# A change to a kernel

A Trainium2 kernel in Tile for eight cores. Each change is traced through the code before it is run; then its result is given, and at the end why.

## The inputs

From the reference program:

~~~python
D_MODEL = 1024
BATCH = 1
SEQ = 1024
DEPTH = 1
HEAD_DIM = 64
BLOCK = 128
NEG_INF = -1e30
A_HEADS = 8
A_KV_HEADS = 2
A_WINDOW = 128
B_HEADS = 8
B_PATTERNS = ((128, 1), (512, 4), (2048, 16))
C_HEADS = 8
IDX_HEADS = 4
IDX_DIM = 64
TOPK_MAX = 256
D_HEADS = 8
N_BRANCH = 4
BRANCH_WIDTH = 8 * HEAD_DIM
N_ALIBI_HEADS = A_HEADS + B_HEADS + C_HEADS
D_FF = 2816
CONV_WIDTH = 3
LN_EPS = 1e-5
DEEPNORM_ALPHA = (2 * DEPTH) ** 0.25
DEEPNORM_BETA = (8 * DEPTH) ** -0.25
IN_SPLIT_SIZES = (
    A_HEADS * HEAD_DIM, A_KV_HEADS * HEAD_DIM, A_KV_HEADS * HEAD_DIM,
    B_HEADS * HEAD_DIM, B_HEADS * HEAD_DIM, B_HEADS * HEAD_DIM,
    C_HEADS * HEAD_DIM, HEAD_DIM, HEAD_DIM, IDX_HEADS * IDX_DIM, IDX_DIM, IDX_HEADS,
    D_HEADS * HEAD_DIM, D_HEADS * HEAD_DIM, D_HEADS * HEAD_DIM, D_HEADS,
)
IN_WIDTH = sum(IN_SPLIT_SIZES)
kernel_name = "hybrid_gated_parallel_mixer_deepnorm"
_drawn_inputs = setup_float32
def setup_float32(seed: int = 0) -> dict:
    key = jax.random.key(0)
    ks = jax.random.split(key, 17)
    nrm = lambda k, shape, scale: jax.random.normal(k, shape, jnp.float32) * scale
    return {
        "x": nrm(ks[0], (BATCH, SEQ, D_MODEL), 1.0),
        "w_in": nrm(ks[1], (DEPTH, D_MODEL, IN_WIDTH), D_MODEL ** -0.5),
        "b_forget": jnp.linspace(1.0, 6.0, D_HEADS, dtype=jnp.float32)[None] + nrm(ks[2], (DEPTH, D_HEADS), 0.1),
        "sinks": nrm(ks[3], (DEPTH, A_HEADS), 0.5),
        "w_branch": nrm(ks[4], (DEPTH, N_BRANCH, BRANCH_WIDTH, D_MODEL), BRANCH_WIDTH ** -0.5),
        "w_gate": nrm(ks[5], (DEPTH, D_MODEL, N_BRANCH * D_MODEL), D_MODEL ** -0.5),
        "b_gate": nrm(ks[6], (DEPTH, N_BRANCH * D_MODEL), 0.1),
        "w_out": nrm(ks[7], (DEPTH, D_MODEL, D_MODEL), DEEPNORM_BETA * D_MODEL ** -0.5),
        "ln1_g": 1.0 + nrm(ks[8], (DEPTH, D_MODEL), 0.02),
        "ln1_b": nrm(ks[9], (DEPTH, D_MODEL), 0.02),
        "w_up": nrm(ks[10], (DEPTH, D_MODEL, D_FF), D_MODEL ** -0.5),
        "w_ffn_gate": nrm(ks[11], (DEPTH, D_MODEL, D_FF), D_MODEL ** -0.5),
        "conv_w": nrm(ks[12], (DEPTH, CONV_WIDTH, D_FF), CONV_WIDTH ** -0.5),
        "conv_b": nrm(ks[13], (DEPTH, D_FF), 0.02),
        "w_down": nrm(ks[14], (DEPTH, D_FF, D_MODEL), DEEPNORM_BETA * D_FF ** -0.5),
        "ln2_g": 1.0 + nrm(ks[15], (DEPTH, D_MODEL), 0.02),
        "ln2_b": nrm(ks[16], (DEPTH, D_MODEL), 0.02),
    }
def setup_float32(seed=0):
    import zlib
    import numpy as np
    out = dict(_drawn_inputs(seed))
    spreads = {}
    factors = {'sinks': 6.62,
     'b_gate': 7.101,
     'ln1_g': 2.854,
     'ln1_b': 2.708,
     'conv_b': 8.0,
     'ln2_g': 2.863,
     'ln2_b': 2.858}
    for name, (base, spread) in spreads.items():
        noise = np.random.default_rng([zlib.crc32(name.encode()), seed]).standard_normal(out[name].shape)
        drawn = base * np.exp(spread * noise) if base else spread * noise
        out[name] = jnp.asarray(drawn.astype(out[name].dtype))
    for name, factor in factors.items():
        out[name] = (out[name] * factor).astype(out[name].dtype)
    return out
def setup_inputs():
    return {k: jnp.asarray(v).astype(jnp.bfloat16) for k, v in setup_float32(0).items()}
~~~

## The kernel

This version passes the check below. Parts that the changes do not touch are left out, as marked.

~~~python
from contextlib import ExitStack
import numpy as np
import ml_dtypes
import concourse.bass as bass
from concourse import mybir
from concourse.kernels.custom_comms import mesh
BF = mybir.dt.bfloat16
F32 = mybir.dt.float32
ACT = mybir.ActivationFunctionType
ALU = mybir.AluOpType
AX = mybir.AxisListType
G8 = [list(range(8))]
NEG = -1.0e30
ALPHA = 2.0 ** 0.25
LN_EPS = 1e-5
TOPK = 256
OFF = dict(aq=0, ak=512, av=640, bq=768, bk=1280, bv=1792, cq=2304, ck=2816, cv=2880,
           ciq=2944, cik=3200, ciw=3264, dq=3268, dk=3780, dv=4292, df=4804)
NBIS = 18
def input_shard_spec():
    return {}
def _split3(a):
    a = np.asarray(a, np.float32)
    h = a.astype(ml_dtypes.bfloat16)
    r = a - h.astype(np.float32)
    m = r.astype(ml_dtypes.bfloat16)
    r = r - m.astype(np.float32)
    return h, m, r.astype(ml_dtypes.bfloat16)
# ... lines 29 to 32 left out
    ident = np.eye(128, dtype=np.float32).astype(bf)
    causal = np.where(j <= p, 0.0, NEG).astype(bf)
# ... lines 35 to 50 left out
    def augq(slope, rows):
        sl = [np.full(len(rows), float(v), np.float32) for v in _split3(slope)]
        qs = [v.astype(np.float32) for v in _split3(-(np.float32(slope) * rows.astype(np.float32)))]
        return np.stack(sl + sl + qs).astype(bf)
# ... lines 55 to 61 left out
    return dict(ident=ident, masks=masks, augk=augk, qab=qab, qc=qc,
                tri=np.concatenate([tri, st8, pw], axis=1), qpos=qpos)
def kernel(tc, ins, outs):
    nc = tc.nc
    sy, act, dve, pe, pool = nc.sync, nc.scalar, nc.vector, nc.tensor, nc.gpsimd
    C = {k: nc.inline_tensor(np.ascontiguousarray(v), name="cst_" + k) for k, v in _consts().items()}
# ... lines 68 to 72 left out
    KB = 1024
    with tc.sbuf_pool(name="cp", bufs=1) as cp, tc.sbuf_pool(name="wp", bufs=1) as wp, \
         tc.psum_pool(name="ps", bufs=1) as ps, \
         tc.tile_pool(name="dp", bufs=1, space=bass.MemoryType.DRAM) as dp, ExitStack() as est:
        ap_cm = tc.sbuf_pool(name="ap", bufs=1)
        ap = ap_cm.__enter__()
        def S_tile(name):
            return ps.tile([128, 1024], F32, tag="S", bufs=2, name=name)
        def T_tile(name, dt=BF):
            return ps.tile([128, 1024 if dt == BF else 512], dt, tag="T", bufs=2, name=name)
        def M_tile(name):
            return ps.tile([128, 512], F32, tag="M", bufs=1, name=name)
        def O_tile(name):
            return ps.tile([128, 8, 64], F32, tag="O", bufs=1, name=name)
        R1, R2, R3 = 0, 45 * KB, 89 * KB
        R4, R6 = R2 + 24 * KB, 137 * KB
        ident_t = cp.tile([128, 128], BF, name="ident")
        ident = ident_t[:]
        sy.dma_start(out=ident, in_=C["ident"][:])
        xo = cp.tile([128, 1024], BF, name="xo")
        sy.dma_start(out=xo[:], in_=x[bass.ds(spid * 128, 128), :])
        wK = wp.tile([128, 8, 452], BF, name="wK", offset=R1)
        def load_wk(o, n):
            sy.dma_start(out=wK[:, :, o:o + n], in_=w_in[:, 2816 + o:2816 + o + n].rearrange("(k p) c -> p k c", p=128))
        load_wk(0, 128)
        load_wk(384, 68)
        qpos = cp.tile([128, 1], F32, name="qpos")
        sy.dma_start(out=qpos[:], in_=C["qpos"][bass.ds(spid, 1)].rearrange("o p i -> (o p) i"))
        tri = cp.tile([128, 136 + NBIS + 1], F32, name="tri")
        sy.dma_start(out=tri[:], in_=C["tri"][:])
        xr = [wp.tile([128, 1024], BF, name="xr%d" % b, offset=R3 + 2048 * b) for b in range(8)]
        for b in range(8):
            for h in range(2):
                sy.dma_start(out=xr[b][:, 512 * h:512 * h + 512], in_=x[b * 128:(b + 1) * 128, 512 * h:512 * h + 512])
        wH = wp.tile([128, 8, 584], BF, name="wH", offset=R1 + 7232 + 8192)
        def load_head(j, nm):
            o = OFF[nm] + ((spid // 4) * 64 if nm in ("ak", "av") else spid * 64)
            sy.dma_start(out=wH[:, :, j * 64:(j + 1) * 64], in_=w_in[:, bass.ds(o, 64)].rearrange("(k p) c -> p k c", p=128))
        HCOL = ["bq", "bk", "dq", "dk", "aq", "ak", "av", "bv", "dv"]
        for nm in ("bq", "bk"):
            load_head(HCOL.index(nm), nm)
        for o in (128, 256):
            load_wk(o, 128)
        for nm in ("bv", "dv", "av"):
            load_head(HCOL.index(nm), nm)
        sy.dma_start(out=wH[:, :, 576:577], in_=w_in[:, bass.ds(OFF["df"] + spid, 1)].rearrange("(k p) c -> p k c", p=128))
        qkT = {nm: ap.tile([73, 1024], BF, name="T" + nm) for nm in ("bq", "bk", "dq", "dk", "aq", "ak")}
        qcT = wp.tile([73, 8, 128], BF, name="qcT", offset=R4)
        ckT = wp.tile([73, 1024], BF, name="ckT", offset=R4 + 2048)
        ciqT = ap.tile([128, 4, 128], BF, name="ciqT")
        masks = cp.tile([128, 256 + 1024], BF, name="masks")
        maskA, causal, maskB = masks[:, 0:256], masks[:, 128:256], masks[:, 256:1280]
        sy.dma_start(out=masks[:], in_=C["masks"][:])
        sk0 = cp.tile([128, 2], BF, name="sk0")
        sy.dma_start(out=sk0[:, 0:1], in_=ins["sinks"][0:1, bass.ds(spid, 1)].to_broadcast([128, 1]))
        sy.dma_start(out=sk0[:, 1:2], in_=ins["b_forget"][0:1, bass.ds(spid, 1)].to_broadcast([128, 1]))
        for i, nm in ((1, "b"), (0, "a")):
            sy.dma_start(out=qkT[nm + "k"][64:73, :], in_=C["augk"][:])
            sy.dma_start(out=qkT[nm + "q"][64:73, :], in_=C["qab"][bass.ds(spid, 1), :, i, :].rearrange("o a q -> (o a) q"))
        for nm in ("dq", "dk", "aq", "ak"):
            load_head(HCOL.index(nm), nm)
        wQ = wp.tile([128, 8, 512], BF, name="wQ", offset=R1 + 7232)
# ... lines 135 to 137 left out
        sy.dma_start(out=qcT[64:73, :, :], in_=C["qc"][bass.ds(spid, 1)].rearrange("o a h q -> (o a) h q"))
        sy.dma_start(out=ckT[64:73, :], in_=C["augk"][:])
        vr = cp.tile([128, 128], BF, name="vr")
        vr2 = cp.tile([8, 128], BF, name="vr2")
        dve.memset(vr[0:32, :], 0.0)
        sy.dma_start(out=vr[0:4, :], in_=ins["b_gate"][0, bass.ds(spid * 512, 512)].rearrange("(t p) -> t p", p=128))
        sy.dma_start(out=vr[32:98, :], in_=ins["conv_w"][0].rearrange("j (t p) -> (j t) p", p=128))
        sy.dma_start(out=vr[98:120, :], in_=ins["conv_b"][0].rearrange("(t p) -> t p", p=128))
        sy.dma_start(out=vr[120:128, :], in_=ins["ln1_g"][0].rearrange("(t p) -> t p", p=128))
        sy.dma_start(out=vr2[:], in_=ins["ln1_b"][0].rearrange("(t p) -> t p", p=128))
        dve.memset(qkT["dq"][64:73, :], 1.0)
        sk = cp.tile([128, 3], F32, name="sk")
        dve.tensor_copy(out=sk[:, 0:2], in_=sk0[:])
        dve.tensor_scalar(out=sk[:, 2:3], in0=sk[:, 0:1], scalar1=-1.0, scalar2=None, op0=ALU.mult)
        zer = cp.tile([128, 1], BF, name="zer")
        dve.memset(zer[:], 0.0)
        gt = ap.tile([128, 32, 128], BF, name="gt")
        vecs = cp.tile([128, 136], F32, name="vecs")
        bg2 = cp.tile([128, 4], F32, name="bg2")
        cw, cb = vecs[:, 32:98], vecs[:, 98:120]
        g1, b1 = vecs[:, 120:128], vecs[:, 128:136]
        wg = wp.tile([128, 8, 512], BF, name="wg", offset=R2 + 8 * KB)
        gs = wp.tile([128, 8, 4, 128], BF, name="gs", offset=R2 + 16 * KB)
# ... lines 161 to 163 left out
        def gate(u):
            j, half = u // 2, u % 2
            m = M_tile("gm")
            for k in range(8):
                pe.matmul(m[:].rearrange("p (r q) -> p r q", r=4), lhsT=wg[:, k, j * 128:j * 128 + 128], rhs=xT[:, 4 * half:4 * half + 4, k, :],
                          start=(k == 0), stop=(k == 7))
            act.activation(gs[:, 4 * half:4 * half + 4, j, :], m[:].rearrange("p (r q) -> p r q", r=4), ACT.Tanh,
                           scale=0.5, bias=bg2[:, j:j + 1])
        xoT = ap.tile([128, 8, 128], BF, name="xoT")
# ... lines 173 to 176 left out
        mine = ap.tile([128, 192], BF, name="mine")
        rec = wp.tile([128, 8, 192], BF, name="rec", offset=R4 + 4096)
        kc = M_tile("kc")
        for half, o in ((0, 0), (1, 384)):
# ... lines 181 to 187 left out
        xT = wp.tile([128, 8, 8, 128], BF, name="xT", offset=R1 + 7232 + 8192 + 9344)
        def x_transpose(b):
            t = T_tile("tx")
            for k in range(8):
                pe.transpose(t[:, k * 128:(k + 1) * 128], xr[b][:, k * 128:(k + 1) * 128], ident)
            o = xT[:, b, :, :].rearrange("p k q -> p (k q)")
            if b % 2 == 0:
                dve.tensor_copy(out=o, in_=t[:])
            else:
                act.copy(o, t[:])
        for b in range(8):
            x_transpose(b)
        def proj_qk(j, qn, kn):
            s = S_tile("pj")
            for half in range(2):
                for k in range(8):
                    pe.matmul(s[:, half * 512:half * 512 + 512].rearrange("p (r q) -> p r q", r=4), lhsT=wH[:, k, j * 128:j * 128 + 128],
                              rhs=xT[:, 4 * half:4 * half + 4, k, :], start=(k == 0), stop=(k == 7))
            for half in range(2):
                c = slice(half * 512, half * 512 + 512)
                act.activation(qkT[qn][0:64, c], s[0:64, c], ACT.Copy, scale=0.125)
                dve.tensor_copy(out=qkT[kn][0:64, c], in_=s[64:128, c])
        proj_qk(0, "bq", "bk")
        iw = cp.tile([128, 4], F32, name="iw")
        qp = S_tile("qi")
# ... lines 213 to 216 left out
        for k in range(8):
            pe.matmul(qp[:, 512:516], lhsT=xoT[:, k, :], rhs=wK[:, k, 448:452], start=(k == 0), stop=(k == 7))
        act.activation(ciqT[64:128, :, :].rearrange("p h q -> p (h q)"), qp[64:128, 0:512], ACT.Copy)
        dve.tensor_copy(out=iw[:], in_=qp[:, 512:516])
        score = wp.tile([128, 1024], F32, name="score", offset=R6)
        kio = wp.tile([128, 1024], F32, name="kio", offset=R6 + 4096)
        rels = [wp.tile([128, 1024], F32, name="rel%d" % i, offset=R6 + 8192 + 4096 * i) for i in range(2)]
        cum = wp.tile([128, 1024], F32, name="cum", offset=R6 + 4096)
        junk = wp.tile([128, 1024], BF, name="junk", offset=R6 + 12288)
        junk2 = wp.tile([128, 1024], BF, name="junk2", offset=R6 + 12288 + 2048)
        th = cp.tile([128, 8], F32, name="th")
        H = cp.tile([128, NBIS + 1], F32, name="H")
        lo0, hi0, mid, c1, s2, g, rem, lo = (th[:, i:i + 1] for i in range(8))
# ... lines 230 to 259 left out
        Gs = wp.tile([128, 1024], BF, name="Gs", offset=R6 + 8192)
        Es = wp.tile([128, 1024], BF, name="Es", offset=R6 + 8192 + 2048)
        selM = wp.tile([128, 1024], BF, name="selM", offset=R4 + 10240)
# ... lines 263 to 269 left out
        vsb = wp.tile([128, 8, 192], BF, name="vsb", offset=R4 + 7168)
        fl = cp.tile([128, 8], F32, name="fl")
        for b0 in range(0, 8, 4):
            m = S_tile("pv")
            for b in range(b0, b0 + 4):
                o = (b - b0) * 256
                for k in range(8):
                    pe.matmul(m[:, o:o + 193], lhsT=xT[:, b, k, :], rhs=wH[:, k, 384:577],
                              start=(k == 0), stop=(k == 7))
            mm = m[:].rearrange("p (b f) -> p b f", b=4)
            act.copy(vsb[:, b0:b0 + 4, :], mm[:, :, 0:192])
            dve.tensor_copy(out=fl[:, b0:b0 + 4].unsqueeze(2), in_=mm[:, :, 192:193])
        z = cp.tile([128, 8], F32, name="z")
        az = cp.tile([128, 8], F32, name="az")
# ... lines 284 to 291 left out
        c8 = cp.tile([8, 128], F32, name="c8")
# ... lines 293 to 295 left out
        off8 = cp.tile([8, 1], F32, name="off8")
        dve.tensor_copy(out=off8[:], in_=mc2[0:8, 0:1])
        dve.tensor_scalar(out=c8[:], in0=c8[:], scalar1=off8[:, 0:1], scalar2=None, op0=ALU.add)
        cs = cp.tile([8, 3, 128], BF, name="cs")
# ... lines 300 to 303 left out
        csd = dp.tile([3, 1024], BF, name="csd")
        sy.dma_start(out=csd[:].rearrange("t (b f) -> b t f", b=8), in_=cs[:])
        sy.dma_start(out=qkT["dk"][64:67, :], in_=csd[:])
# ... lines 307 to 312 left out
        Pb = [wp.tile([128, 1024], BF, name="P%d" % i, offset=R4 + 12288 + 2048 * i) for i in range(2)]
        PTb = [wp.tile([128, 1024], BF, name="PT%d" % i, offset=R4 + 16384 + 2048 * i) for i in range(2)]
        def unit(q_ap, k_ap, K, n, mask_ap, mask_lo, v_of, O, oi, negm, l, sink=False):
            W_ = n * 128
            s = S_tile("sc")
            for c0 in range(0, W_, 512):
                c1_ = min(W_, c0 + 512)
                m0 = max(c0, mask_lo)
                has = m0 < c1_
                pe.matmul(s[:, c0:c1_], lhsT=q_ap, rhs=k_ap[0:K, c0:c1_], start=True, stop=not has)
                if has:
                    pe.matmul(s[:, m0:c1_], lhsT=ident, rhs=mask_ap[:, m0 - mask_lo:c1_ - mask_lo], start=False, stop=True)
            dve.tensor_reduce(out=negm, in_=s[:, 0:W_], axis=AX.X, op=ALU.max, negate=True)
            if sink:
                dve.tensor_scalar(out=negm, in0=negm, scalar1=sk[:, 2:3], scalar2=None, op0=ALU.min)
            P = Pb[cnt_u[0] % 2]
            act.activation(P[:, 0:W_], s[:, 0:W_], ACT.Exp, bias=negm, accum_out=l)
            t = T_tile("pt")
            for b in range(n):
                pe.transpose(t[:, b * 128:(b + 1) * 128], P[:, b * 128:(b + 1) * 128], ident)
            PT = PTb[cnt_u[0] % 2]
            cnt_u[0] += 1
            if cnt_u[0] % 2:
                act.copy(PT[:, 0:W_], t[:, 0:W_])
            else:
                dve.tensor_copy(out=PT[:, 0:W_], in_=t[:, 0:W_])
            for b in range(n):
                pe.matmul(O[:, oi, :], lhsT=PT[:, b * 128:(b + 1) * 128], rhs=v_of(b), start=(b == 0), stop=(b == n - 1))
        def finish(O, l, o_out):
            r = cp.tile([128, 8], F32, name="rl", bufs=2)
            dve.reciprocal(out=r[:], in_=l[:])
            dve.tensor_tensor(out=o_out, in0=O, in1=r[:].unsqueeze(2).to_broadcast([128, 8, 64]), op=ALU.mult)
        def stats(nm):
            return cp.tile([128, 8], F32, name="m" + nm), cp.tile([128, 8], F32, name="l" + nm)
        orow = {nm: ap.tile([128, 8, 64], BF, name="or" + nm) for nm in "abcd"}
        ost = {nm: ap.tile([128, 8, 64], BF, name="os" + nm) for nm in "abd"}
        wb = wp.tile([128, 16, 1024], BF, name="wb", offset=R3)
        wo = wp.tile([128, 8, 1024], BF, name="wo", offset=R3 + 32768)
        wu = wp.tile([128, 11, 8, 256], BF, name="wu", offset=R1)
        wf = wp.tile([128, 11, 8, 256], BF, name="wf", offset=R2)
        def load_branch(n):
            for h in range(4):
                sy.dma_start(out=wb[:, 4 * n + h, :], in_=ins["w_branch"][0, n, 128 * h:128 * h + 128, :])
        for n in (1, 3, 0, 2):
            load_branch(n)
        for n in range(8):
            sy.dma_start(out=wo[:, n, :], in_=ins["w_out"][0, 128 * n:128 * n + 128, :])
        def load_cols(t, nm, n):
            for h in range(2):
                sy.dma_start(out=t[:, n, 4 * h:4 * h + 4, :],
                             in_=ins[nm][0, 512 * h:512 * h + 512, n * 256:(n + 1) * 256].rearrange("(k p) c -> p k c", p=128))
        mB, lB = stats("B")
        OB = O_tile("OB")
        for i in range(8):
            unit(qkT["bq"][:, i * 128:(i + 1) * 128], qkT["bk"], 73, i + 1, maskB[:, (7 - i) * 128:], 0,
                 lambda b: vsb[:, b, 64:128], OB, i, mB[:, i:i + 1], lB[:, i:i + 1])
# ... lines 369 to 374 left out
        finish(OB[:], lB, ost["b"][:])
        mesh.tile_mesh_alltoall_device(tc, orow["b"][:], ost["b"][:], replica_groups=G8, stream="b")
        mD, lD = stats("D")
        OD = O_tile("OD")
        for i in range(8):
            unit(qkT["dq"][0:67, i * 128:(i + 1) * 128], qkT["dk"], 67, i + 1, causal, i * 128,
                 lambda b: vsb[:, b, 128:192], OD, i, mD[:, i:i + 1], lD[:, i:i + 1])
# ... lines 382 to 385 left out
        finish(OD[:], lD, ost["d"][:])
        mesh.tile_mesh_alltoall_device(tc, orow["d"][:], ost["d"][:], replica_groups=G8, stream="d")
        def cquery(j):
            m = M_tile("qc")
            for k in range(8):
                pe.matmul(m[:, 0:128], lhsT=wQ[:, k, j * 128:j * 128 + 128], rhs=xoT[:, k, :], start=(k == 0), stop=(k == 7))
            act.activation(qcT[0:64, 2 * j, :], m[0:64, 0:128], ACT.Copy, scale=0.125)
            act.activation(qcT[0:64, 2 * j + 1, :], m[64:128, 0:128], ACT.Copy, scale=0.125)
        dve.tensor_copy(out=ckT[0:64, :].rearrange("p (r q) -> p r q", r=8), in_=rec[0:64, :, 0:128])
        mA, lA = stats("A")
        OA = O_tile("OA")
        for i in range(8):
            q = qkT["aq"][:, i * 128:(i + 1) * 128]
            if i == 0:
                unit(q, qkT["ak"], 73, 1, causal, 0, lambda b: vsb[:, b, 0:64], OA, i, mA[:, 0:1], lA[:, 0:1], sink=True)
            else:
                unit(q, qkT["ak"][:, (i - 1) * 128:(i + 1) * 128], 73, 2, maskA, 0,
                     lambda b, i=i: vsb[:, i - 1 + b, 0:64], OA, i, mA[:, i:i + 1], lA[:, i:i + 1], sink=True)
            if i % 2 == 0:
                cquery(i // 2)
        es = cp.tile([128, 8], F32, name="es")
        act.activation(es[:], mA[:], ACT.Exp, bias=sk[:, 0:1])
        dve.tensor_add(out=lA[:], in0=lA[:], in1=es[:])
        finish(OA[:], lA, ost["a"][:])
        mesh.tile_mesh_alltoall_device(tc, orow["a"][:], ost["a"][:], replica_groups=G8, stream="a")
# ... lines 411 to 414 left out
        mg = ap.tile([128, 8, 128], F32, name="mg")
        mT = cp.tile([128, 8, 128], BF, name="mT")
        def branch(n, nm, first=False, last=False):
            oT = ap.tile([128, 4, 128], BF, name="oT", bufs=2)
            t = T_tile("ot")
            src = orow[nm][:].rearrange("p h f -> p (h f)")
            for k in range(4):
                pe.transpose(t[:, k * 128:(k + 1) * 128], src[:, k * 128:(k + 1) * 128], ident)
            act.copy(oT[:].rearrange("p k r -> p (k r)"), t[:, 0:512])
            for d0 in (0, 4):
                m = S_tile("bm") if last else M_tile("bm")
                for j in range(4):
                    for k in range(4):
                        pe.matmul(m[:, j * 128:(j + 1) * 128], lhsT=wb[:, n * 4 + k, (d0 + j) * 128:(d0 + j) * 128 + 128],
                                  rhs=oT[:, k, :], start=(k == 0), stop=(k == 3))
                mv = m[:, 0:512].rearrange("p (d r) -> p d r", d=4)
                g = gt[:, 8 * n + d0:8 * n + d0 + 4, :]
                if first:
                    dve.scalar_tensor_tensor(out=mg[:, d0:d0 + 4, :], in0=g, scalar=1.0, in1=mv, op0=ALU.add, op1=ALU.mult)
                    continue
                pr = ap.tile([128, 4, 128], F32, name="pr", bufs=2)
                dve.scalar_tensor_tensor(out=pr[:], in0=g, scalar=1.0, in1=mv, op0=ALU.add, op1=ALU.mult)
                if last:
                    dve.tensor_add(out=mT[:, d0:d0 + 4, :], in0=mg[:, d0:d0 + 4, :], in1=pr[:])
                else:
                    pool.tensor_add(out=mg[:, d0:d0 + 4, :], in0=mg[:, d0:d0 + 4, :], in1=pr[:])
        mC, lC = stats("C")
        OC = O_tile("OC")
        for h in range(8):
            unit(qcT[:, h, :], ckT, 73, 8, selM, 0, lambda b: rec[:, b, 128:192], OC, h, mC[:, h:h + 1], lC[:, h:h + 1])
            if h == 1:
                branch(1, "b", first=True)
            if h == 3:
                branch(3, "d")
            if h == 5:
                branch(0, "a")
        finish(OC[:], lC, orow["c"][:])
        dum = cp.tile([128, 4], F32, name="dum")
        act.activation(dum[:, 0:1], lC[:, 7:8], ACT.Sqrt)
        branch(2, "c", last=True)
        ap_cm.__exit__(None, None, None)
        lp = est.enter_context(tc.sbuf_pool(name="lp", bufs=1, reuse_waits="tile"))
        for n in range(6, 11):
            load_cols(wf, "w_ffn_gate", n)
        r1 = lp.tile([128, 1024], F32, name="r1")
        st1 = cp.tile([128, 2, 6], F32, name="st1")
        y = S_tile("y")
        for hf in range(2):
            c = slice(hf * 512, hf * 512 + 512)
            for k in range(8):
                pe.matmul(y[:, c], lhsT=mT[:, k, :], rhs=wo[:, k, c], start=(k == 0), stop=(k == 7))
            dve.scalar_tensor_tensor(out=r1[:, c], in0=y[:, c], scalar=0.5 / ALPHA, in1=xo[:, c], op0=ALU.mult, op1=ALU.add)
            dve.bn_stats(out=st1[:, hf, :], in_=r1[:, c])
        wd_ = wp.tile([128, 22, 1024], BF, name="wdn", offset=R3)
        for n in range(22):
            sy.dma_start(out=wd_[:, n, :], in_=ins["w_down"][0, 128 * n:128 * n + 128, :])
        def rstd(st, nm):
            mv = cp.tile([128, 2], F32, name="mv" + nm)
            rs = cp.tile([128, 1], F32, name="rs" + nm)
            dve.bn_aggr(out=mv[:], in_=st[:].rearrange("p a b -> p (a b)"))
            dve.tensor_scalar(out=rs[:], in0=mv[:, 1:2], scalar1=LN_EPS / (ALPHA * ALPHA), scalar2=None, op0=ALU.add)
            act.activation(rs[:], rs[:], ACT.Sqrt)
            dve.reciprocal(out=rs[:], in_=rs[:])
            return mv, rs
        mv1, rs1 = rstd(st1, "1")
        act.activation(dum[:, 1:2], rs1[:], ACT.Gelu_apprx_tanh)
        xn = lp.tile([128, 1024], BF, name="xn")
        x1T = lp.tile([128, 8, 128], BF, name="x1T")
        t = T_tile("x1t")
        for hf in range(2):
            c = slice(hf * 512, hf * 512 + 512)
            dve.tensor_scalar(out=xn[:, c], in0=r1[:, c], scalar1=mv1[:, 0:1], scalar2=rs1[:, 0:1], op0=ALU.subtract, op1=ALU.mult)
            for k in range(4 * hf, 4 * hf + 4):
                pe.transpose(t[:, k * 128:(k + 1) * 128], xn[:, k * 128:(k + 1) * 128], ident)
        for k in range(8):
            if k % 2 == 0:
                dve.tensor_scalar(out=x1T[:, k, :], in0=t[:, k * 128:(k + 1) * 128], scalar1=g1[:, k:k + 1], scalar2=b1[:, k:k + 1],
                                  op0=ALU.mult, op1=ALU.add)
            else:
                act.activation(x1T[:, k, :], t[:, k * 128:(k + 1) * 128], ACT.Identity, scale=g1[:, k:k + 1], bias=b1[:, k:k + 1])
        cv = lp.tile([128, 22, 128], F32, name="cv")
        hal = lp.tile([128, 22, 2], BF, name="hal")
        cw3 = cw.rearrange("p (j f) -> p j f", j=3)
        g8 = [(0, 8), (8, 16), (16, 22)]
        def ff_mm(w, name, a, b):
            m = S_tile(name)
            for f in range(a, b):
                for k in range(8):
                    pe.matmul(m[:, (f - a) * 128:(f - a + 1) * 128], lhsT=w(k, f), rhs=x1T[:, k, :],
                              start=(k == 0), stop=(k == 7))
            return m
        for a, b in g8:
            m = ff_mm(lambda k, f: wu[:, f // 2, k, f % 2 * 128:f % 2 * 128 + 128], "am", a, b)
# ... lines 508 to 510 left out
            for j in (1, 0):
                for f in range(a, b):
                    dve.scalar_tensor_tensor(out=cv[:, f, 2 - j:128], in0=m[:, (f - a) * 128:(f - a + 1) * 128 - 2 + j],
                                             scalar=cw3[:, j, f:f + 1], in1=cv[:, f, 2 - j:128], op0=ALU.mult, op1=ALU.add)
        halr = lp.tile([128, 9, 44], BF, name="halr")
        halz = lp.tile([128, 8, 44], BF, name="halz")
# ... lines 517 to 519 left out
        hs = lp.tile([128, 22, 2], F32, name="hs")
        hq = lp.tile([128, 3, 22], F32, name="hq")
# ... lines 522 to 528 left out
        fgS = wp.tile([128, 22, 128], BF, name="fgS", offset=R6 + 5728)
        for a, b in g8:
            m = ff_mm(lambda k, f: wf[:, f // 2, k, f % 2 * 128:f % 2 * 128 + 128], "fm", a, b)
            n = (b - a) * 128
            if a == 8:
                dve.tensor_scalar(out=fgS[:, a:b, :].rearrange("p f r -> p (f r)"), in0=m[:, 0:n], scalar1=1.0 / ALPHA, scalar2=None, op0=ALU.mult)
            else:
                act.activation(fgS[:, a:b, :].rearrange("p f r -> p (f r)"), m[:, 0:n], ACT.Copy, scale=1.0 / ALPHA)
        hT = wp.tile([128, 22, 128], BF, name="hT", offset=R6 + 5728 + 5632)
        ge = lp.tile([128, 22, 128], BF, name="ge")
        for a, b in ((0, 6), (6, 12), (12, 18), (18, 22)):
            act.activation(ge[:, a:b, :], cv[:, a:b, :], ACT.Gelu_apprx_tanh)
            dve.tensor_tensor(out=hT[:, a:b, :], in0=ge[:, a:b, :], in1=fgS[:, a:b, :], op=ALU.mult)
        act.activation(dum[:, 2:3], ge[:, 21, 0:1], ACT.Sqrt, scale=0.0, bias=1.0)
        gb2 = wp.tile([128, 2, 1024], BF, name="gb2", offset=R1 + 24 * KB)
        sy.dma_start(out=gb2[:, 0, :], in_=ins["ln2_g"][0:1, :].to_broadcast([128, 1024]))
        sy.dma_start(out=gb2[:, 1, :], in_=ins["ln2_b"][0:1, :].to_broadcast([128, 1024]))
        y2 = S_tile("y2")
        st2 = cp.tile([128, 2, 6], F32, name="st2")
        for hf in range(2):
            c = slice(hf * 512, hf * 512 + 512)
            for k in range(4):
                pe.matmul(y2[:, hf * 512 + k * 128:hf * 512 + (k + 1) * 128], lhsT=x1T[:, 4 * hf + k, :], rhs=ident,
                          start=(k == 0), stop=False, skip_group_check=True)
            for f in range(22):
                pe.matmul(y2[:, c], lhsT=hT[:, f, :], rhs=wd_[:, f, c], start=False, stop=(f == 21), skip_group_check=True)
            dve.bn_stats(out=st2[:, hf, :], in_=y2[:, c])
        mv2, rs2 = rstd(st2, "2")
        xf = wp.tile([128, 1024], F32, name="xf", offset=R1 + 16 * KB)
        fins = [lp.tile([128, 256], BF, name="fin%d" % j) for j in range(4)]
        every = [wp.tile([128, 8, 256], BF, name="ev%d" % j, offset=R1 + 4096 * j) for j in range(4)]
        for j in range(4):
            c = slice(j * 256, j * 256 + 256)
            dve.scalar_tensor_tensor(out=xf[:, c], in0=y2[:, c], scalar=mv2[:, 0:1], in1=gb2[:, 0, c], op0=ALU.subtract, op1=ALU.mult)
            dve.scalar_tensor_tensor(out=fins[j][:], in0=xf[:, c], scalar=rs2[:, 0:1], in1=gb2[:, 1, c], op0=ALU.mult, op1=ALU.add)
        with tc.collective(replica_groups=G8, shared_outs=[e[:] for e in every], sems=4, stream="o") as cc:
# ... lines 565 to 570 left out
~~~

## The check

Each version is built for the chip and then run in the instruction-level simulator with its race detector on. The run must end, and the outputs must be finite and agree with the reference within bounds. A version can fail by a data race, a semaphore race, a deadlock, NaN or inf, wrong values, a read of memory that it has not written, or a refusal by the build. The simulator fills memory that was never written with NaN and refuses most reads of bytes that still belong to an earlier tile. Tile gives a tile its slot at its first write; tiles of one tag take their slots in the order in which the code first writes them, while other ready work may be reordered; a deadlock over slots is found when the kernel is built. The race detector takes semaphore waits and drains, with what follows from them, as order. Queue order serves between TensorE's matmuls and transposes, except in the row-tile case below; on another engine it does not order a compute instruction's write after an earlier compute instruction's read, whatever the distance. It also counts as data races, when nothing orders them, two engines on one PSUM bank and 32-partition quadrant, reads included; two matmuls from different row tiles of one tiling mode into one bank and quadrant; and two Pool instructions in which different Q7 cores both read or both write the same 16 partitions, the cores being counted from each operand's start partition. A wait on an engine's compute instruction covers its earlier compute instructions. Most reads of SBUF or PSUM bytes last written under another tensor's name are refused, padding included.

## Change 1, to the kernel above

~~~diff
--- before.py
+++ after.py
@@ -83,7 +83,7 @@
         def M_tile(name):
             return ps.tile([128, 512], F32, tag="M", bufs=1, name=name)
         def O_tile(name):
-            return ps.tile([128, 8, 64], F32, tag="O", bufs=1, name=name)
+            return ps.tile([128, 4, 64], F32, tag="O", bufs=2, name=name)
         R1, R2, R3 = 0, 45 * KB, 89 * KB
         R4, R6 = R2 + 24 * KB, 137 * KB
         ident_t = cp.tile([128, 128], BF, name="ident")
@@ -101,21 +101,21 @@
         tri = cp.tile([128, 136 + NBIS + 1], F32, name="tri")
         sy.dma_start(out=tri[:], in_=C["tri"][:])
         xr = [wp.tile([128, 1024], BF, name="xr%d" % b, offset=R3 + 2048 * b) for b in range(8)]
-        for b in range(8):
-            for h in range(2):
-                sy.dma_start(out=xr[b][:, 512 * h:512 * h + 512], in_=x[b * 128:(b + 1) * 128, 512 * h:512 * h + 512])
         wH = wp.tile([128, 8, 584], BF, name="wH", offset=R1 + 7232 + 8192)
         def load_head(j, nm):
             o = OFF[nm] + ((spid // 4) * 64 if nm in ("ak", "av") else spid * 64)
             sy.dma_start(out=wH[:, :, j * 64:(j + 1) * 64], in_=w_in[:, bass.ds(o, 64)].rearrange("(k p) c -> p k c", p=128))
         HCOL = ["bq", "bk", "dq", "dk", "aq", "ak", "av", "bv", "dv"]
-        for nm in ("bq", "bk"):
-            load_head(HCOL.index(nm), nm)
-        for o in (128, 256):
-            load_wk(o, 128)
+        for b in range(8):
+            for h in range(2):
+                sy.dma_start(out=xr[b][:, 512 * h:512 * h + 512], in_=x[b * 128:(b + 1) * 128, 512 * h:512 * h + 512])
+            if b in (5, 6):
+                load_head(b - 5, HCOL[b - 5])
         for nm in ("bv", "dv", "av"):
             load_head(HCOL.index(nm), nm)
         sy.dma_start(out=wH[:, :, 576:577], in_=w_in[:, bass.ds(OFF["df"] + spid, 1)].rearrange("(k p) c -> p k c", p=128))
+        for o in (128, 256):
+            load_wk(o, 128)
         qkT = {nm: ap.tile([73, 1024], BF, name="T" + nm) for nm in ("bq", "bk", "dq", "dk", "aq", "ak")}
         qcT = wp.tile([73, 8, 128], BF, name="qcT", offset=R4)
         ckT = wp.tile([73, 1024], BF, name="ckT", offset=R4 + 2048)
@@ -198,26 +198,42 @@
         for b in range(8):
             x_transpose(b)
         def proj_qk(j, qn, kn):
-            s = S_tile("pj")
             for half in range(2):
+                s = S_tile("pj")
                 for k in range(8):
-                    pe.matmul(s[:, half * 512:half * 512 + 512].rearrange("p (r q) -> p r q", r=4), lhsT=wH[:, k, j * 128:j * 128 + 128],
+                    pe.matmul(s[:, 0:512].rearrange("p (r q) -> p r q", r=4), lhsT=wH[:, k, j * 128:j * 128 + 128],
                               rhs=xT[:, 4 * half:4 * half + 4, k, :], start=(k == 0), stop=(k == 7))
-            for half in range(2):
                 c = slice(half * 512, half * 512 + 512)
-                act.activation(qkT[qn][0:64, c], s[0:64, c], ACT.Copy, scale=0.125)
-                dve.tensor_copy(out=qkT[kn][0:64, c], in_=s[64:128, c])
+                if half == 0:
+                    act.activation(qkT[qn][0:64, c], s[0:64, 0:512], ACT.Copy, scale=0.125)
+                    act.copy(qkT[kn][0:64, c], s[64:128, 0:512])
+                else:
+                    dve.tensor_scalar(out=qkT[qn][0:64, c], in0=s[0:64, 0:512], scalar1=0.125, scalar2=None, op0=ALU.mult)
+                    dve.tensor_copy(out=qkT[kn][0:64, c], in_=s[64:128, 0:512])
         proj_qk(0, "bq", "bk")
+        vsb = wp.tile([128, 8, 192], BF, name="vsb", offset=R4 + 7168)
+        fl = cp.tile([128, 8], F32, name="fl")
+        for b0 in range(0, 8, 4):
+            m = S_tile("pv")
+            for b in range(b0, b0 + 4):
+                o = (b - b0) * 256
+                for k in range(8):
+                    pe.matmul(m[:, o:o + 193], lhsT=xT[:, b, k, :], rhs=wH[:, k, 384:577],
+                              start=(k == 0), stop=(k == 7))
+            mm = m[:].rearrange("p (b f) -> p b f", b=4)
+            act.copy(vsb[:, b0:b0 + 4, :], mm[:, :, 0:192])
+            dve.tensor_copy(out=fl[:, b0:b0 + 4].unsqueeze(2), in_=mm[:, :, 192:193])
         iw = cp.tile([128, 4], F32, name="iw")
-        qp = S_tile("qi")
+        qp = M_tile("qi")
         for h in range(4):
             for k in range(8):
                 pe.matmul(qp[64:128, h * 128:(h + 1) * 128],
                           lhsT=wK[:, k, 128 + h * 64:192 + h * 64], rhs=xoT[:, k, :], start=(k == 0), stop=(k == 7))
+        qw = T_tile("qw", F32)
         for k in range(8):
-            pe.matmul(qp[:, 512:516], lhsT=xoT[:, k, :], rhs=wK[:, k, 448:452], start=(k == 0), stop=(k == 7))
-        act.activation(ciqT[64:128, :, :].rearrange("p h q -> p (h q)"), qp[64:128, 0:512], ACT.Copy)
-        dve.tensor_copy(out=iw[:], in_=qp[:, 512:516])
+            pe.matmul(qw[:, 0:4], lhsT=xoT[:, k, :], rhs=wK[:, k, 448:452], start=(k == 0), stop=(k == 7))
+        act.activation(ciqT[64:128, :, :].rearrange("p h q -> p (h q)"), qp[64:128, :], ACT.Copy)
+        dve.tensor_copy(out=iw[:], in_=qw[:, 0:4])
         score = wp.tile([128, 1024], F32, name="score", offset=R6)
         kio = wp.tile([128, 1024], F32, name="kio", offset=R6 + 4096)
         rels = [wp.tile([128, 1024], F32, name="rel%d" % i, offset=R6 + 8192 + 4096 * i) for i in range(2)]
@@ -267,18 +283,6 @@
         dve.scalar_tensor_tensor(out=Es[:], in0=cum[:], scalar=rem, in1=Es[:], op0=ALU.is_lt, op1=ALU.mult)
         dve.tensor_tensor(out=Gs[:], in0=Gs[:], in1=Es[:], op=ALU.add)
         dve.tensor_scalar(out=selM[:], in0=Gs[:], scalar1=1.0, scalar2=1e30, op0=ALU.subtract, op1=ALU.mult)
-        vsb = wp.tile([128, 8, 192], BF, name="vsb", offset=R4 + 7168)
-        fl = cp.tile([128, 8], F32, name="fl")
-        for b0 in range(0, 8, 4):
-            m = S_tile("pv")
-            for b in range(b0, b0 + 4):
-                o = (b - b0) * 256
-                for k in range(8):
-                    pe.matmul(m[:, o:o + 193], lhsT=xT[:, b, k, :], rhs=wH[:, k, 384:577],
-                              start=(k == 0), stop=(k == 7))
-            mm = m[:].rearrange("p (b f) -> p b f", b=4)
-            act.copy(vsb[:, b0:b0 + 4, :], mm[:, :, 0:192])
-            dve.tensor_copy(out=fl[:, b0:b0 + 4].unsqueeze(2), in_=mm[:, :, 192:193])
         z = cp.tile([128, 8], F32, name="z")
         az = cp.tile([128, 8], F32, name="az")
         dve.tensor_scalar(out=z[:], in0=fl[:], scalar1=sk[:, 1:2], scalar2=None, op0=ALU.add)
@@ -312,7 +316,8 @@
         cnt_u = [0]
         Pb = [wp.tile([128, 1024], BF, name="P%d" % i, offset=R4 + 12288 + 2048 * i) for i in range(2)]
         PTb = [wp.tile([128, 1024], BF, name="PT%d" % i, offset=R4 + 16384 + 2048 * i) for i in range(2)]
-        def unit(q_ap, k_ap, K, n, mask_ap, mask_lo, v_of, O, oi, negm, l, sink=False):
+        def unit(q_ap, k_ap, K, n, mask_ap, mask_lo, v_of, acc, i, sink=False):
+            O, oi, negm, l = acc.slot(i)
             W_ = n * 128
             s = S_tile("sc")
             for c0 in range(0, W_, 512):
@@ -338,12 +343,27 @@
                 dve.tensor_copy(out=PT[:, 0:W_], in_=t[:, 0:W_])
             for b in range(n):
                 pe.matmul(O[:, oi, :], lhsT=PT[:, b * 128:(b + 1) * 128], rhs=v_of(b), start=(b == 0), stop=(b == n - 1))
-        def finish(O, l, o_out):
-            r = cp.tile([128, 8], F32, name="rl", bufs=2)
-            dve.reciprocal(out=r[:], in_=l[:])
-            dve.tensor_tensor(out=o_out, in0=O, in1=r[:].unsqueeze(2).to_broadcast([128, 8, 64]), op=ALU.mult)
-        def stats(nm):
-            return cp.tile([128, 8], F32, name="m" + nm), cp.tile([128, 8], F32, name="l" + nm)
+            if sink:
+                es = cp.tile([128, 1], F32, name="es", bufs=2)
+                act.activation(es[:], negm, ACT.Exp, bias=sk[:, 0:1])
+                dve.tensor_add(out=l, in0=l, in1=es[:])
+            acc.finish(i)
+        class Acc:
+            def __init__(self, nm, o_out):
+                self.nm, self.o_out = nm, o_out
+                self.m = cp.tile([128, 8], F32, name="m" + nm)
+                self.l = cp.tile([128, 8], F32, name="l" + nm)
+            def slot(self, i):
+                if i % 4 == 0:
+                    self.O = O_tile("O" + self.nm)
+                return self.O, i % 4, self.m[:, i:i + 1], self.l[:, i:i + 1]
+            def finish(self, i):
+                if i % 4 != 3:
+                    return
+                c = slice(i - 3, i + 1)
+                r = cp.tile([128, 4], F32, name="rl", bufs=4)
+                dve.reciprocal(out=r[:], in_=self.l[:, c])
+                dve.tensor_tensor(out=self.o_out[:, c, :], in0=self.O[:], in1=r[:].unsqueeze(2).to_broadcast([128, 4, 64]), op=ALU.mult)
         orow = {nm: ap.tile([128, 8, 64], BF, name="or" + nm) for nm in "abcd"}
         ost = {nm: ap.tile([128, 8, 64], BF, name="os" + nm) for nm in "abd"}
         wb = wp.tile([128, 16, 1024], BF, name="wb", offset=R3)
@@ -361,29 +381,25 @@
             for h in range(2):
                 sy.dma_start(out=t[:, n, 4 * h:4 * h + 4, :],
                              in_=ins[nm][0, 512 * h:512 * h + 512, n * 256:(n + 1) * 256].rearrange("(k p) c -> p k c", p=128))
-        mB, lB = stats("B")
-        OB = O_tile("OB")
+        B = Acc("B", ost["b"])
         for i in range(8):
             unit(qkT["bq"][:, i * 128:(i + 1) * 128], qkT["bk"], 73, i + 1, maskB[:, (7 - i) * 128:], 0,
-                 lambda b: vsb[:, b, 64:128], OB, i, mB[:, i:i + 1], lB[:, i:i + 1])
+                 lambda b: vsb[:, b, 64:128], B, i)
             if i == 0:
                 proj_qk(1, "dq", "dk")
             if i == 4:
                 proj_qk(2, "aq", "ak")
             if i % 2 == 1:
                 gate(i // 2)
-        finish(OB[:], lB, ost["b"][:])
         mesh.tile_mesh_alltoall_device(tc, orow["b"][:], ost["b"][:], replica_groups=G8, stream="b")
-        mD, lD = stats("D")
-        OD = O_tile("OD")
+        D = Acc("D", ost["d"])
         for i in range(8):
             unit(qkT["dq"][0:67, i * 128:(i + 1) * 128], qkT["dk"], 67, i + 1, causal, i * 128,
-                 lambda b: vsb[:, b, 128:192], OD, i, mD[:, i:i + 1], lD[:, i:i + 1])
+                 lambda b: vsb[:, b, 128:192], D, i)
             if i % 2 == 1:
                 gate(4 + i // 2)
         mesh.tile_mesh_alltoall_device(tc, gt[:].rearrange("p (r j) q -> p r (j q)", r=8), gs[:].rearrange("p r j q -> p r (j q)"),
                                        replica_groups=G8, stream="g")
-        finish(OD[:], lD, ost["d"][:])
         mesh.tile_mesh_alltoall_device(tc, orow["d"][:], ost["d"][:], replica_groups=G8, stream="d")
         def cquery(j):
             m = M_tile("qc")
@@ -392,22 +408,8 @@
             act.activation(qcT[0:64, 2 * j, :], m[0:64, 0:128], ACT.Copy, scale=0.125)
             act.activation(qcT[0:64, 2 * j + 1, :], m[64:128, 0:128], ACT.Copy, scale=0.125)
         dve.tensor_copy(out=ckT[0:64, :].rearrange("p (r q) -> p r q", r=8), in_=rec[0:64, :, 0:128])
-        mA, lA = stats("A")
-        OA = O_tile("OA")
-        for i in range(8):
-            q = qkT["aq"][:, i * 128:(i + 1) * 128]
-            if i == 0:
-                unit(q, qkT["ak"], 73, 1, causal, 0, lambda b: vsb[:, b, 0:64], OA, i, mA[:, 0:1], lA[:, 0:1], sink=True)
-            else:
-                unit(q, qkT["ak"][:, (i - 1) * 128:(i + 1) * 128], 73, 2, maskA, 0,
-                     lambda b, i=i: vsb[:, i - 1 + b, 0:64], OA, i, mA[:, i:i + 1], lA[:, i:i + 1], sink=True)
-            if i % 2 == 0:
-                cquery(i // 2)
-        es = cp.tile([128, 8], F32, name="es")
-        act.activation(es[:], mA[:], ACT.Exp, bias=sk[:, 0:1])
-        dve.tensor_add(out=lA[:], in0=lA[:], in1=es[:])
-        finish(OA[:], lA, ost["a"][:])
-        mesh.tile_mesh_alltoall_device(tc, orow["a"][:], ost["a"][:], replica_groups=G8, stream="a")
+        for j in range(4):
+            cquery(j)
         for n in range(11):
             load_cols(wu, "w_up", n)
         for n in range(6):
@@ -438,19 +440,31 @@
                     dve.tensor_add(out=mT[:, d0:d0 + 4, :], in0=mg[:, d0:d0 + 4, :], in1=pr[:])
                 else:
                     pool.tensor_add(out=mg[:, d0:d0 + 4, :], in0=mg[:, d0:d0 + 4, :], in1=pr[:])
-        mC, lC = stats("C")
-        OC = O_tile("OC")
+        A = Acc("A", ost["a"])
+        Cc = Acc("C", orow["c"])
+        def unit_a(i):
+            q = qkT["aq"][:, i * 128:(i + 1) * 128]
+            if i == 0:
+                unit(q, qkT["ak"], 73, 1, causal, 0, lambda b: vsb[:, b, 0:64], A, i, sink=True)
+            else:
+                unit(q, qkT["ak"][:, (i - 1) * 128:(i + 1) * 128], 73, 2, maskA, 0,
+                     lambda b: vsb[:, i - 1 + b, 0:64], A, i, sink=True)
+        for i in range(4):
+            unit_a(i)
         for h in range(8):
-            unit(qcT[:, h, :], ckT, 73, 8, selM, 0, lambda b: rec[:, b, 128:192], OC, h, mC[:, h:h + 1], lC[:, h:h + 1])
-            if h == 1:
+            unit(qcT[:, h, :], ckT, 73, 8, selM, 0, lambda b: rec[:, b, 128:192], Cc, h)
+            if h < 4:
+                unit_a(4 + h)
+            if h == 3:
+                mesh.tile_mesh_alltoall_device(tc, orow["a"][:], ost["a"][:], replica_groups=G8, stream="a")
+            if h == 2:
                 branch(1, "b", first=True)
-            if h == 3:
+            if h == 4:
                 branch(3, "d")
-            if h == 5:
+            if h == 6:
                 branch(0, "a")
-        finish(OC[:], lC, orow["c"][:])
         dum = cp.tile([128, 4], F32, name="dum")
-        act.activation(dum[:, 0:1], lC[:, 7:8], ACT.Sqrt)
+        act.activation(dum[:, 0:1], Cc.l[:, 7:8], ACT.Sqrt)
         branch(2, "c", last=True)
         ap_cm.__exit__(None, None, None)
         lp = est.enter_context(tc.sbuf_pool(name="lp", bufs=1, reuse_waits="tile"))
@@ -458,12 +472,12 @@
             load_cols(wf, "w_ffn_gate", n)
         r1 = lp.tile([128, 1024], F32, name="r1")
         st1 = cp.tile([128, 2, 6], F32, name="st1")
-        y = S_tile("y")
         for hf in range(2):
             c = slice(hf * 512, hf * 512 + 512)
+            y = S_tile("y")
             for k in range(8):
-                pe.matmul(y[:, c], lhsT=mT[:, k, :], rhs=wo[:, k, c], start=(k == 0), stop=(k == 7))
-            dve.scalar_tensor_tensor(out=r1[:, c], in0=y[:, c], scalar=0.5 / ALPHA, in1=xo[:, c], op0=ALU.mult, op1=ALU.add)
+                pe.matmul(y[:, 0:512], lhsT=mT[:, k, :], rhs=wo[:, k, c], start=(k == 0), stop=(k == 7))
+            dve.scalar_tensor_tensor(out=r1[:, c], in0=y[:, 0:512], scalar=0.5 / ALPHA, in1=xo[:, c], op0=ALU.mult, op1=ALU.add)
             dve.bn_stats(out=st1[:, hf, :], in_=r1[:, c])
         wd_ = wp.tile([128, 22, 1024], BF, name="wdn", offset=R3)
         for n in range(22):
@@ -480,38 +494,42 @@
         act.activation(dum[:, 1:2], rs1[:], ACT.Gelu_apprx_tanh)
         xn = lp.tile([128, 1024], BF, name="xn")
         x1T = lp.tile([128, 8, 128], BF, name="x1T")
-        t = T_tile("x1t")
         for hf in range(2):
             c = slice(hf * 512, hf * 512 + 512)
+            t = T_tile("x1t")
             dve.tensor_scalar(out=xn[:, c], in0=r1[:, c], scalar1=mv1[:, 0:1], scalar2=rs1[:, 0:1], op0=ALU.subtract, op1=ALU.mult)
-            for k in range(4 * hf, 4 * hf + 4):
-                pe.transpose(t[:, k * 128:(k + 1) * 128], xn[:, k * 128:(k + 1) * 128], ident)
-        for k in range(8):
-            if k % 2 == 0:
-                dve.tensor_scalar(out=x1T[:, k, :], in0=t[:, k * 128:(k + 1) * 128], scalar1=g1[:, k:k + 1], scalar2=b1[:, k:k + 1],
-                                  op0=ALU.mult, op1=ALU.add)
-            else:
-                act.activation(x1T[:, k, :], t[:, k * 128:(k + 1) * 128], ACT.Identity, scale=g1[:, k:k + 1], bias=b1[:, k:k + 1])
+            for j in range(4):
+                k = 4 * hf + j
+                pe.transpose(t[:, j * 128:(j + 1) * 128], xn[:, k * 128:(k + 1) * 128], ident)
+            for j in range(4):
+                k = 4 * hf + j
+                if hf == 1:
+                    dve.tensor_scalar(out=x1T[:, k, :], in0=t[:, j * 128:(j + 1) * 128], scalar1=g1[:, k:k + 1], scalar2=b1[:, k:k + 1],
+                                      op0=ALU.mult, op1=ALU.add)
+                else:
+                    act.activation(x1T[:, k, :], t[:, j * 128:(j + 1) * 128], ACT.Identity, scale=g1[:, k:k + 1], bias=b1[:, k:k + 1])
         cv = lp.tile([128, 22, 128], F32, name="cv")
         hal = lp.tile([128, 22, 2], BF, name="hal")
         cw3 = cw.rearrange("p (j f) -> p j f", j=3)
-        g8 = [(0, 8), (8, 16), (16, 22)]
-        def ff_mm(w, name, a, b):
-            m = S_tile(name)
+        ge = lp.tile([128, 22, 128], BF, name="ge")
+        hT = wp.tile([128, 22, 128], BF, name="hT", offset=R6)
+        g4 = [(a, min(22, a + 4)) for a in range(0, 22, 4)]
+        def ff_mm(w, m, a, b):
             for f in range(a, b):
                 for k in range(8):
-                    pe.matmul(m[:, (f - a) * 128:(f - a + 1) * 128], lhsT=w(k, f), rhs=x1T[:, k, :],
+                    pe.matmul(m[:, (f - a) * 128:(f - a + 1) * 128], lhsT=w[:, f // 2, k, f % 2 * 128:f % 2 * 128 + 128], rhs=x1T[:, k, :],
                               start=(k == 0), stop=(k == 7))
-            return m
-        for a, b in g8:
-            m = ff_mm(lambda k, f: wu[:, f // 2, k, f % 2 * 128:f % 2 * 128 + 128], "am", a, b)
+        for i, (a, b) in enumerate(g4):
+            m = M_tile("am") if i % 3 == 2 else T_tile("am", F32)
+            ff_mm(wu, m, a, b)
             for f in range(a, b):
                 act.activation(cv[:, f, :], m[:, (f - a) * 128:(f - a + 1) * 128], ACT.Identity, scale=cw3[:, 2, f:f + 1], bias=cb[:, f:f + 1])
             dve.tensor_copy(out=hal[:, a:b, :], in_=m[:, 0:(b - a) * 128].rearrange("p (f r) -> p f r", r=128)[:, :, 126:128])
-            for j in (1, 0):
-                for f in range(a, b):
+            for f in range(a, b):
+                for j in (1, 0):
                     dve.scalar_tensor_tensor(out=cv[:, f, 2 - j:128], in0=m[:, (f - a) * 128:(f - a + 1) * 128 - 2 + j],
                                              scalar=cw3[:, j, f:f + 1], in1=cv[:, f, 2 - j:128], op0=ALU.mult, op1=ALU.add)
+            act.activation(ge[:, a:b, 2:128], cv[:, a:b, 2:128], ACT.Gelu_apprx_tanh)
         halr = lp.tile([128, 9, 44], BF, name="halr")
         halz = lp.tile([128, 8, 44], BF, name="halz")
         dve.memset(halr[:, 0, :], 0.0)
@@ -526,40 +544,37 @@
         dve.tensor_add(out=hq[:, 0, :], in0=hq[:, 0, :], in1=hq[:, 1, :])
         dve.tensor_add(out=cv[:, :, 0], in0=cv[:, :, 0], in1=hq[:, 0, :])
         dve.tensor_add(out=cv[:, :, 1], in0=cv[:, :, 1], in1=hq[:, 2, :])
-        fgS = wp.tile([128, 22, 128], BF, name="fgS", offset=R6 + 5728)
-        for a, b in g8:
-            m = ff_mm(lambda k, f: wf[:, f // 2, k, f % 2 * 128:f % 2 * 128 + 128], "fm", a, b)
-            n = (b - a) * 128
-            if a == 8:
-                dve.tensor_scalar(out=fgS[:, a:b, :].rearrange("p f r -> p (f r)"), in0=m[:, 0:n], scalar1=1.0 / ALPHA, scalar2=None, op0=ALU.mult)
-            else:
-                act.activation(fgS[:, a:b, :].rearrange("p f r -> p (f r)"), m[:, 0:n], ACT.Copy, scale=1.0 / ALPHA)
-        hT = wp.tile([128, 22, 128], BF, name="hT", offset=R6 + 5728 + 5632)
-        ge = lp.tile([128, 22, 128], BF, name="ge")
-        for a, b in ((0, 6), (6, 12), (12, 18), (18, 22)):
-            act.activation(ge[:, a:b, :], cv[:, a:b, :], ACT.Gelu_apprx_tanh)
-            dve.tensor_tensor(out=hT[:, a:b, :], in0=ge[:, a:b, :], in1=fgS[:, a:b, :], op=ALU.mult)
+        act.activation(ge[:, :, 0:2], cv[:, :, 0:2], ACT.Gelu_apprx_tanh)
+        for a, b in ((0, 8), (8, 16), (16, 22)):
+            m = S_tile("fm")
+            ff_mm(wf, m, a, b)
+            for c0 in range(a, b, 4):
+                c1 = min(b, c0 + 4)
+                dve.scalar_tensor_tensor(out=hT[:, c0:c1, :], in0=m[:, (c0 - a) * 128:(c1 - a) * 128].rearrange("p (f r) -> p f r", r=128),
+                                         scalar=1.0 / ALPHA, in1=ge[:, c0:c1, :], op0=ALU.mult, op1=ALU.mult)
         act.activation(dum[:, 2:3], ge[:, 21, 0:1], ACT.Sqrt, scale=0.0, bias=1.0)
         gb2 = wp.tile([128, 2, 1024], BF, name="gb2", offset=R1 + 24 * KB)
         sy.dma_start(out=gb2[:, 0, :], in_=ins["ln2_g"][0:1, :].to_broadcast([128, 1024]))
         sy.dma_start(out=gb2[:, 1, :], in_=ins["ln2_b"][0:1, :].to_broadcast([128, 1024]))
-        y2 = S_tile("y2")
         st2 = cp.tile([128, 2, 6], F32, name="st2")
+        y2 = []
         for hf in range(2):
             c = slice(hf * 512, hf * 512 + 512)
+            y = S_tile("y2")
+            y2.append(y)
             for k in range(4):
-                pe.matmul(y2[:, hf * 512 + k * 128:hf * 512 + (k + 1) * 128], lhsT=x1T[:, 4 * hf + k, :], rhs=ident,
+                pe.matmul(y[:, k * 128:(k + 1) * 128], lhsT=x1T[:, 4 * hf + k, :], rhs=ident,
                           start=(k == 0), stop=False, skip_group_check=True)
             for f in range(22):
-                pe.matmul(y2[:, c], lhsT=hT[:, f, :], rhs=wd_[:, f, c], start=False, stop=(f == 21), skip_group_check=True)
-            dve.bn_stats(out=st2[:, hf, :], in_=y2[:, c])
+                pe.matmul(y[:, 0:512], lhsT=hT[:, f, :], rhs=wd_[:, f, c], start=False, stop=(f == 21), skip_group_check=True)
+            dve.bn_stats(out=st2[:, hf, :], in_=y[:, 0:512])
         mv2, rs2 = rstd(st2, "2")
         xf = wp.tile([128, 1024], F32, name="xf", offset=R1 + 16 * KB)
         fins = [lp.tile([128, 256], BF, name="fin%d" % j) for j in range(4)]
         every = [wp.tile([128, 8, 256], BF, name="ev%d" % j, offset=R1 + 4096 * j) for j in range(4)]
         for j in range(4):
             c = slice(j * 256, j * 256 + 256)
-            dve.scalar_tensor_tensor(out=xf[:, c], in0=y2[:, c], scalar=mv2[:, 0:1], in1=gb2[:, 0, c], op0=ALU.subtract, op1=ALU.mult)
+            dve.scalar_tensor_tensor(out=xf[:, c], in0=y2[j // 2][:, j % 2 * 256:j % 2 * 256 + 256], scalar=mv2[:, 0:1], in1=gb2[:, 0, c], op0=ALU.subtract, op1=ALU.mult)
             dve.scalar_tensor_tensor(out=fins[j][:], in0=xf[:, c], scalar=rs2[:, 0:1], in1=gb2[:, 1, c], op0=ALU.mult, op1=ALU.add)
         with tc.collective(replica_groups=G8, shared_outs=[e[:] for e in every], sems=4, stream="o") as cc:
             inc = [cc.remote_dma_broadcast_einops(every[j][:], fins[j][:], remote_sem=cc.sems[j], repeat="R p f -> S p R f") for j in range(4)]
~~~

### Trace

**Step 1. Hunks in order.**
- `O_tile`: shape [128,8,64] to [128,4,64], tag O, `bufs` 1 to 2 (PSUM).
- Loads: `bq` and `bk` head loads move between the `xr` loads; `load_wk(128)` and `load_wk(256)` move after the `df` column.
- `proj_qk`: one S tile per half, with evacuations split by half.
- `vsb`/`fl` block moves ahead of `iw`; `qp` becomes an M tile, and a new T tile `qw` holds four columns.
- `unit`, `Acc`: O tile per four units, `es` [128,1], `rl` [128,4] with `bufs=4`.
- B and D loops use `Acc`; A units move beside the C units; `cquery` runs alone.
- `y`: S tile per half; `x1t`: T tile per half.
- FFN: up tiles in T and M, `ge` early, `hT` at `R6`, `fgS` removed, product read from PSUM.
- `y2`: two S tiles, kept in a list.

**Step 2. PSUM space.** The pool is `ps`, with `bufs=1` by default and four tags. Per partition PSUM has 16 KiB in 8 banks of 2 KiB, as the Trainium skill's PSUM page states. Tag S is [128,1024] F32, 4096 bytes, two banks, `bufs=2`: 4 banks. Tag T is 1024 BF or 512 F32, 2048 bytes, one bank, `bufs=2`: 2 banks. Tag M is 2048 bytes, `bufs=1`: 1 bank. Before the change, O was 8·64·4 = 2048 bytes, one slot: 1 bank. The sum was 4+2+1+1 = 8, exactly full.

After it, O is 4·64·4 = 1024 bytes with two slots. In raw bytes the sum is 8192+4096+2048+2048 = 16384, again exactly full. But a Tile PSUM tile is padded to whole banks, and two live tiles never share one. Each O slot then takes 2048 bytes: 4+2+1+2 = 9 banks, 18432 bytes against 16384. Does any printed line lower another tag? `S_tile`, `T_tile` and `M_tile` are unchanged, and S keeps 1024 columns even where only 512 are used. The pool stays open to the end, so nothing is returned. The demand exceeds the space by one bank.

**Step 3. The other reading of the same line.** Suppose the two O slots were packed into one bank. `OB` for units 0..3 is read by DVE in `Acc.finish(3)`: `in0=self.O[:]`. Unit 4 begins the next O tile, and `pe.matmul(O[:, oi, :], ...)` writes it in the other half of that bank. They are different tiles, so the byte ranges do not overlap. Unit 4's PE path waits on its own exp and PT copy, not necessarily on that DVE read. With bank tracking across the slots they would be ordered; without it the detector would see PE and DVE on one bank and quadrant. Packing is therefore the less supported reading, and it carries a risk of its own.

**Step 4. Slot order of O.** A units 0..3 fill OA1 and finish it at i=3. C h=0 opens OC1. Then `unit_a(4)` opens OA2, which takes OA1's freed slot if two slots exist. At h=3 the C unit finishes OC1, then `unit_a(7)` finishes OA2. h=4 opens OC2. At most two O tiles are open, so no cycle appears.

**Step 5. Weight loads.** At b=5, `load_head(0,"bq")`; at b=6, `load_head(1,"bk")`, matching `HCOL` indices 0 and 1. The `pv` matmul reads `wH[:, k, 384:577]`: av is index 6 (384..448), bv 7 (448..512), dv 8 (512..576), df at 576. All are loaded in code before the moved block. `wK[:, k, 128:384]` is loaded by `load_wk(128,128)` and `load_wk(256,128)`, still ahead of `qi`.

**Step 6. Placement of `vsb`.** `R4+7168`, length 8·192·2 = 3072, ends at `R4+10240`, where `selM` starts. `rec` runs from `R4+4096` to `R4+7168`. The early write meets no printed neighbour.

**Step 7. `proj_qk` and `qi`.** Half 0: ACT reads `s[0:64,0:512]` and `s[64:128,0:512]`; half 1: DVE reads both. Shapes are 64×512, and the scale 0.125 is kept. `qp` writes only partitions 64..127, and the copy reads `qp[64:128, :]`, so the unwritten half is not read. `qw[:, 0:4]` is written, and exactly that is read. M and T slots are one bank each, so 512 F32 columns fit.

**Step 8. Softmax sums.** Previously `es` was exp(`mA` + sink) over eight columns; now each sink unit does `act.activation(es[:], negm, ACT.Exp, bias=sk[:, 0:1])` and adds to its own column `l` before `acc.finish(i)`. `finish(3)` reads columns 0..3 and `finish(7)` columns 4..7, each already summed. O is filled in all four indices. The sqrt preload still reads a written column, `Cc.l[:, 7:8]`.

**Step 9. Branch order.** `branch(1,"b")` at h=2, `branch(3,"d")` at h=4, `branch(0,"a")` at h=6. The exchange of a is issued at h=3, after `unit_a(7)`, so `orow["a"]` has a writer in code before its reader. `mg` is first written by `first=True`, before either Pool add.

**Step 10. LN1.** Each `x1t` tile holds j=0..3 at columns 0..511. hf=0: ACT reads k=0..3. hf=1: DVE reads k=4..7. Each half transposes its own `xn` columns.

**Step 11. FFN.** `g4` gives (0,4), (4,8), (8,12), ..., (20,22): six groups, with i%3==2 taking M. Group 0 writes columns 0..511 of T, one bank. The last group writes 256 columns and reads `(b - a) * 128` = 256. `ge[:, a:b, 2:128]` is taken after both taps; columns 0:2 of `ge` follow the halo additions to `cv`. Together they cover `ge`.

The gate product takes S tiles of 8, 8 and 6 blocks; (16,22) gives chunks 16..20 and 20..22, with columns 0..512 and 512..768. One PSUM input and one SBUF input suit VectorE. `hT` spans `R6` to `R6`+5632, beyond `wdn`, whose end is 89+44 = 133 KiB; `R6` is 137 KiB. The left-out halo lines are not guessed at.

**Step 12. LN2.** `y2` holds two S tiles, one per half; `y2[j // 2][:, j % 2 * 256:...]` for j=0..3 gives tile 0 columns 0 and 256, then tile 1 columns 0 and 256, inside the 512 written. Two S slots hold both, and no later S tile follows in the printed lines. The first identity matmul has `start=(k == 0)`, and each half is in its own bank, so no other group's bits are cleared.

**Step 13. Weighing.** Dataflow, indices and slot order hold in the printed code. The one firm fault is `tag="O", bufs=2` beside the unchanged S, T and M: nine banks after padding, met when the build places the pool, before any simulated instruction. If slots were packed below a bank, a PE-DVE bank conflict would be the next candidate, or a pass. The forecast is a refusal for lack of PSUM space.

Verdict before the run: the build refuses it (chance of passing: 23 in 100).

### Result

The version was refused by the build.

~~~text
ValueError: Not enough space for pool "ps" with 18 kb per partition, max_allocated=0 in MemoryType.PSUM. There was 8 banks left
Pool allocated at kernel.py:87
~~~

## Trying a fix

Step 2 found it: `tag="O", bufs=2` takes two padded banks beside 4 for S, 2 for T, 1 for M. Those nine are the message's 18 kb for `ps`; 8 banks were left. One bank must go; letting M share T's two equal-sized slots keeps both O slots, which the A/C interleaving uses here.

~~~diff
--- before.py
+++ after.py
@@ -82,5 +82,5 @@
             return ps.tile([128, 1024 if dt == BF else 512], dt, tag="T", bufs=2, name=name)
         def M_tile(name):
-            return ps.tile([128, 512], F32, tag="M", bufs=1, name=name)
+            return ps.tile([128, 512], F32, tag="T", bufs=2, name=name)
         def O_tile(name):
             return ps.tile([128, 4, 64], F32, tag="O", bufs=2, name=name)
~~~

S, T and O now take 4 + 2 + 2 = 8 banks. The new risk is a deadlock over T slots. In the printed code `qp` with `qw` is the largest set open together, two tiles; gates, `cquery`, branches and `am` tiles are read out before a third is needed. A left-out line that holds one M and two T tiles open would break this, as could a memory fault elsewhere in the large change. A pass is more likely than not. Chance of passing: 72 in 100.

The patched version passed the check.

The run confirms that the pool fits with M on T's tag and that no slot deadlock or race shows; the patched version was not run on a chip. The patch cures the fault. It gives up M's separate bank: gates, `cquery`, branches and units now share two slots, and `M_tile("am") if i % 3 == 2` no longer rotates over three.

## Why change 1 failed

What decides is Tile's pool rule: a PSUM tile is padded to whole 2 KiB banks, so halving the shape to 4·64·4 = 1024 bytes does not halve the slot. The Trainium skill's PSUM page gives eight such banks per partition. Before the change O was one slot of exactly a bank, and the four tags filled the eight with none to spare; that single slot kept the pool within its space.

The trace in hindsight. Step 2 decided it, and its count holds. Step 3's doubt, two tiles packed below a bank, is settled for the build: the slots were counted at a full bank each, and they are still two separate banks in the patched version. Steps 4 to 12 met no simulator run in the refused version, since no program existed. The patched version keeps the printed lines of steps 4 to 12 and met the check, but every M tile there takes a T slot, so what step 7 calls M and T slots are now the same two. Step 11 left the halo lines unseen and rested nothing on them.

To carry over. When a change raises `bufs` on a PSUM tag while shrinking its tile, recount the pool in whole banks per slot, not in bytes, against the eight banks; where the pool already fills them, a bank more for one tag has to come from another, for instance by letting two tags of equal size share their slots.
